# A change to a kernel

A Trainium2 kernel in Tile. Each change is traced through the code before it is run; then its result is given, and at the end why.

## The inputs

From the reference program:

~~~python
D_MODEL = 2048
BATCH = 1
SEQ = 256
DEPTH = 1
HEAD_DIM = 64
N_Q_HEADS = 16
N_KV_HEADS = 2
GQA_GROUP = N_Q_HEADS // N_KV_HEADS
ATTN_WIDTH = N_Q_HEADS * HEAD_DIM
KV_WIDTH = N_KV_HEADS * HEAD_DIM
WINDOW = 128
BLOCK = 128
MIX_WIDTH = D_MODEL
CONV_WIDTH = MIX_WIDTH - ATTN_WIDTH
CONV_GROUP_SIZE = 64
N_CONV_GROUPS = CONV_WIDTH // CONV_GROUP_SIZE
CONV_KERNEL = 31
IN_WIDTH = ATTN_WIDTH + 2 * KV_WIDTH + 2 * CONV_WIDTH
D_FF = 5632
LN_EPS = 1e-5
DEEPNORM_ALPHA = (2.0 * DEPTH) ** 0.25
DEEPNORM_BETA = (8.0 * DEPTH) ** -0.25
ATTN_SCALE = 1.0 / math.sqrt(HEAD_DIM)
kernel_name = "hymba_swa_sink_conformer_conv_macaron_deepnorm"
_drawn_inputs = setup_inputs
def setup_inputs(seed: int = 0) -> dict:
    key = jax.random.key(seed)
    ks = jax.random.split(key, 24)
    L = DEPTH
    nrm = lambda k, shape, s: jax.random.normal(k, shape, jnp.float32) * s
    gain = lambda k, n: 1.0 + nrm(k, (L, n), 0.02)
    return {
        "x": nrm(ks[0], (BATCH, SEQ, D_MODEL), 1.0),
        "ffn1_w_gate": nrm(ks[1], (L, D_MODEL, D_FF), D_MODEL ** -0.5),
        "ffn1_w_up": nrm(ks[2], (L, D_MODEL, D_FF), D_MODEL ** -0.5),
        "ffn1_w_down": nrm(ks[3], (L, D_FF, D_MODEL), D_FF ** -0.5 * DEEPNORM_BETA),
        "ln1_g": gain(ks[4], D_MODEL),
        "ln1_b": nrm(ks[5], (L, D_MODEL), 0.02),
        "w_in": nrm(ks[6], (L, D_MODEL, IN_WIDTH), D_MODEL ** -0.5),
        "b_in": nrm(ks[7], (L, IN_WIDTH), 0.02),
        "attn_sinks": nrm(ks[8], (L, N_Q_HEADS), 0.5),
        "conv_dw_w": nrm(ks[9], (L, CONV_KERNEL, CONV_WIDTH), CONV_KERNEL ** -0.5),
        "conv_dw_b": nrm(ks[10], (L, CONV_WIDTH), 0.02),
        "conv_ln_g": gain(ks[11], CONV_WIDTH),
        "conv_ln_b": nrm(ks[12], (L, CONV_WIDTH), 0.02),
        "w_out": nrm(ks[13], (L, MIX_WIDTH, D_MODEL), MIX_WIDTH ** -0.5 * DEEPNORM_BETA),
        "b_out": nrm(ks[14], (L, D_MODEL), 0.02),
        "ln2_g": gain(ks[15], D_MODEL),
        "ln2_b": nrm(ks[16], (L, D_MODEL), 0.02),
        "ffn2_w_gate": nrm(ks[17], (L, D_MODEL, D_FF), D_MODEL ** -0.5),
        "ffn2_w_up": nrm(ks[18], (L, D_MODEL, D_FF), D_MODEL ** -0.5),
        "ffn2_w_down": nrm(ks[19], (L, D_FF, D_MODEL), D_FF ** -0.5 * DEEPNORM_BETA),
        "ln3_g": gain(ks[20], D_MODEL),
        "ln3_b": nrm(ks[21], (L, D_MODEL), 0.02),
    }
def setup_inputs(seed=0):
    import zlib
    import numpy as np
    out = dict(_drawn_inputs(seed))
    spreads = {}
    factors = {'ln1_g': 2.81,
     'b_in': 6.866,
     'attn_sinks': 48.72,
     'conv_dw_b': 6.252,
     'conv_ln_g': 102.507,
     'conv_ln_b': 102.192,
     'b_out': 29.601,
     'ln2_g': 2.712,
     'ln2_b': 2.874,
     'ln3_g': 23.669,
     'ln3_b': 22.844,
     'ln1_b': 5.714}
    for name, (base, spread) in spreads.items():
        noise = np.random.default_rng([zlib.crc32(name.encode()), seed]).standard_normal(out[name].shape)
        drawn = base * np.exp(spread * noise) if base else spread * noise
        out[name] = __import__('jax').numpy.asarray(drawn.astype(out[name].dtype))
    for name, factor in factors.items():
        out[name] = (out[name] * factor).astype(out[name].dtype)
    return out
~~~

## The kernel

This version passes the check below. Parts that the changes do not touch are left out, as marked.

~~~python
import math
from contextlib import ExitStack
import concourse.bass as bass
import concourse.tile as tile
from concourse import mybir
from concourse._compat import with_exitstack
from concourse.masks import make_identity
F32 = mybir.dt.float32
F32R = mybir.dt.float32r
BF16 = mybir.dt.bfloat16
I32 = mybir.dt.int32
AF = mybir.ActivationFunctionType
ALU = mybir.AluOpType
AX = mybir.AxisListType
PSUM = bass.MemoryType.PSUM
P = 128
D = 2048
S = 256
DFF = 5632
KT = D // P
JT = DFF // P
PARTS = ((0, 12), (12, 28), (28, 44))
KINDS = ("CSCSCC", "CSCCSCCC", None)
BLOCKS = {"S": 7, "C": 4}
UP = ((0, "S"), (2, "C"), (3, "C"), (1, "S"), (4, "C"), (5, "C"), (6, "C"), (7, "C"))
SUMMED = (0, 1)
JG = 2
NC_ = D // 512
HD = 64
NT = 8
CK = 31
ALPHA = 2.0 ** 0.25
SCALE = 1.0 / math.sqrt(HD)
EPS = 1e-5
NEG = -1e30
RSQRT_SEED = float(0x5F3759DF)
RAW_BUFS = 4
RING = 8
LEAD = 7
SKEW = 6
BEHIND = 7
LAST = 8
BC = 6
ORDER = "ccqqccqqccqqcc"
CAP = 1.6
FILL = 4.0
CONV_AT = (1, 3, 1)
HB = 5
TURNS = 4
WARM = 15
POOL_FIRST = (2, 3)
POOL_SPLITS = range(8, 76)
ZB = 5
LN_AT = (
# ... lines 55 to 57 left out
ATT = ((1, 1, 3, 3, 6, 8, 9), (1, 2, 4, 4, 6, 8, 9))
ENGINES = {getattr(mybir.EngineType, e) for e in ("PE", "DVE", "Activation", "Pool", "SP")}
class Steps:
    def __init__(self, nc, pool, sources, head, pooled, xT, x_raw, xcat):
        self.nc, self.pool, self.sources, self.head, self.pooled = nc, pool, sources, head, pooled
        self.xT, self.x_raw, self.xcat = xT, x_raw, xcat
        self.loaded = self.open = self.whole = self.done = self.used = self.now = 0
        self.jobs, self.ready, self.pending, self.sets = [], {}, [], 0
        self.later, self.background, self.backlog = [], None, 0.0
        self.most = len(sources)
        n = KT // 2
        self.order = [g * n + t for t in range(TURNS) for g in range(2)]
        self.order += [g * n + t for g in range(2) for t in range(TURNS, n)]
    def get_x(self, k0, nk):
        k = slice(k0, k0 + nk)
        src = self.xT[k0 // 2].rearrange("p (k n) -> p k n", k=2)
        self.nc.sync.dma_start(self.x_raw[:, k], src)
        self.jobs.append((None, self.x_raw[:, k], self.xcat[:, k]))
    def get(self, raw, n, at, width):
        src = self.sources[n][:, at : at + width] if n >= 4 else self.head[n, at // 512]
        self.nc.sync.dma_start(raw[:, at : at + width], src)
        self.jobs.append((n, raw[:, at : at + width], at))
    def raw(self):
        n = self.loaded
        self.loaded += 1
        self.open += 1
        return self.pool.tile([P, 1024], F32, tag="raw", name=f"raw{n}", bufs=RAW_BUFS)
# ... lines 85 to 105 left out
    def load_set(self, n):
        raws = [self.raw(), self.extra.tile([P, 1024], F32, tag="rawx", name=f"rawx{n}", bufs=2)]
        self.sets += 1
        self.loaded += 3
        for raw, src in zip(raws, self.sources[n][0]):
            self.nc.sync.dma_start(raw, src)
        self.jobs += [(n, raws, self.first), (n + 3, raws, self.rest)]
    def upper(self, n, raw):
        pair = [self.pool.tile([P, 1024], F32R, tag=t, name=f"{t}{n}", bufs=RING) for t in ("hi", "lo")]
# ... lines 115 to 119 left out
        def lower():
            for x_, hi, lo in parts:
                self.nc.vector.tensor_tensor(out=lo, in0=x_, in1=hi.bitcast(F32), op=ALU.subtract)
            self.vector(1.16, 1.3)
            self.ready[n] = pair
            while self.whole in self.ready:
                self.whole += 1
        return lower
    def flush(self, most=9):
        while most > 0 and self.pending:
            self.pending.pop(0)()
            most -= 1
    def first(self, n, raws):
        raws.append(self.upper(n, raws[0]))
    def rest(self, last, raws):
# ... lines 135 to 139 left out
        t = [self.act.tile([P, 512], F32, tag="bc", name=f"sum{n}", bufs=BC) for _ in range(2)]
# ... lines 141 to 150 left out
        def ended():
            three()
            self.open -= 1
            self.sets -= 1
            self.load()
        self.pending = [one, two, ended]
    def split(self):
        nc = self.nc
        if not self.jobs:
            return self.flush()
        n, raw, at = self.jobs.pop(0)
        if callable(at):
            at(n, raw)
            self.load()
        elif n is None:
            nc.scalar.copy(at[:, :, 0, :], raw)
            nc.vector.tensor_tensor(out=at[:, :, 1, :], in0=raw, in1=at[:, :, 0, :].bitcast(F32), op=ALU.subtract)
        else:
            if n not in self.ready:
                self.ready[n] = [
                    self.pool.tile([P, 1024], F32R, tag=t, name=f"{t}{n}", bufs=RING) for t in ("hi", "lo")
                ]
            cols = slice(at, at + raw.shape[1])
            hi, lo = (t[:, cols] for t in self.ready[n])
            nc.scalar.copy(hi, raw)
            self.flush()
            eng = nc.gpsimd if n in self.pooled else nc.vector
            eng.tensor_tensor(out=lo, in0=raw, in1=hi.bitcast(F32), op=ALU.subtract)
            if eng is nc.vector:
                self.vector(1.16, 1.3)
            if cols.stop == 1024:
                self.whole = n + 1
        while self.jobs and self.jobs[0][0] == "free":
            self.jobs.pop(0)
            self.open -= 1
            self.load()
    def ahead(self, most):
        while most > 0 and self.jobs:
            n = self.jobs[0][0]
            if n is not None and n >= min(self.used + LEAD, self.done + RING, self.most):
                self.flush(most)
                break
            self.split()
            most -= 1
    def take(self):
        n = self.used
        self.used += 1
        while n >= self.whole:
            if self.pending:
                self.flush(1)
            else:
                self.split()
        return self.ready.pop(n)
    def release(self):
        self.done += 1
    def until(self, n=None):
        self.most = len(self.sources) if n is None else self.used + n
    def at(self, delay, work, after=False):
        self.later.append((self.now + delay, after, work))
    def vector(self, us, ready=0.0):
        self.backlog = max(self.backlog, ready) + us
    def tensor(self, us):
        self.backlog = max(0.0, self.backlog - us)
    def tick(self, us):
        self.tensor(us)
        if self.background is not None:
            self.background()
    def step(self, us=2.6):
        self.now += 1
        self.tensor(us)
        for after in (False, True):
            due = [x for x in self.later if x[0] <= self.now and x[1] == after]
            self.later = [x for x in self.later if not (x[0] <= self.now and x[1] == after)]
            for x in due:
                x[2]()
            if not after:
                self.ahead(2)
        if self.background is not None:
            self.background()
# ... lines 230 to 233 left out
):
    nc = tc.nc
    const = ctx.enter_context(tc.tile_pool(name="const", bufs=1))
    small = ctx.enter_context(tc.tile_pool(name="small", bufs=4))
    wpool = ctx.enter_context(tc.tile_pool(name="wpool", bufs=1))
    act = ctx.enter_context(tc.tile_pool(name="act", bufs=1))
    dram = ctx.enter_context(tc.tile_pool(name="dram", bufs=2, space=bass.MemoryType.DRAM))
    psA = ctx.enter_context(tc.tile_pool(name="psA", bufs=2, space=PSUM))
    psB, psC = (ctx.enter_context(tc.tile_pool(name=n, bufs=2, space=PSUM)) for n in ("psB", "psC"))
    xcat = act.tile([P, KT, 2, S], F32R, tag="xcat", name="xcat0")
    sources = []
    def add_set(kind, both):
        sources.extend(both if kind == "C" else [(both, n) for n in range(4)])
    def down_order(n):
        half = n // 2
        order = [(c, t) for c in range(NC_) for t in range(half)]
        if n <= NT:
            return order
        return sorted(order, key=lambda x_: (x_[0] // 2, x_[0] < 2 and x_[1] >= half - 2, x_[0], x_[1]))
    def add_ffn(wu, wd):
        for (j0, j1), kinds in zip(PARTS, KINDS):
            for g in range(j0 // JG, j1 // JG, 2):
                if g == 0:
                    sources.extend(wu[g + i, q, h] for i in range(2) for q in range(4) for h in range(2))
# ... lines 258 to 260 left out
            if kinds is None:
                sources.extend(wd[c, j0 // 4 + t // 2, t % 2] for c, t in down_order(j1 - j0))
                continue
            for c in range(0, NC_, 2):
                for t, kind in enumerate(kinds, j0 // 2):
                    add_set(kind, [wd[c + i, t // 2, t % 2] for i in range(2)])
    add_ffn(wu1, wd1)
# ... lines 268 to 278 left out
    xt = act.tile([P, 2, D], F32, tag="xt", name="xt")
    st = Steps(nc, wpool, sources, head, pooled, xT, xt.rearrange("p b (k n) -> p (b k) n", n=S), xcat)
    st.load()
    ones = act.tile([P, 1024], BF16, tag="z", name="ones", bufs=ZB)
    nc.vector.memset(ones[:, :256], 1.0)
    idle = psA.tile([P, 2, 512], F32, tag="gu", name="idle")
    for _ in range(WARM):
        nc.tensor.matmul(idle[:, 0, :256], ones[:, :P], ones[:, :256], start=True, stop=True)
    ident = const.tile([P, P], F32, name="ident")
    make_identity(nc, ident)
    mask = const.tile([P, 3 * P], BF16, name="mask")
    nc.gpsimd.memset(mask, 0.0)
    for lo_, base, mult, step in ((0, 0, 1, -1), (P, -1, -1, 1), (2 * P, 0, 1, -1)):
        nc.gpsimd.affine_select(
            out=mask[:, lo_ : lo_ + P], in_=mask[:, lo_ : lo_ + P], compare_op=ALU.is_ge,
            fill=NEG, base=base, pattern=[[step, P]], channel_multiplier=mult,
        )
    bias = const.tile([P, 26], F32, name="bias")
    cw_sb = const.tile([P, NT, CK], F32, name="cw_sb")
    cp_sb = const.tile([P, 3, NT], F32, name="cp_sb")
    psink = const.tile([P, NT, 2, 2], F32, name="psink")
    nsink = const.tile([P, NT, 2, 2], F32, name="nsink")
    def load_constants():
        nc.sync.dma_start(bias, b_in)
        nc.sync.dma_start(cw_sb, cw)
        nc.sync.dma_start(cp_sb, cpar)
        nc.sync.dma_start(
            psink, sinks.rearrange("t b h -> (t b h)").partition_broadcast(P).rearrange("p (t b h) -> p t b h", t=NT, b=2)
        )
        nc.gpsimd.tensor_scalar(out=nsink, in0=psink, scalar1=-1.0, scalar2=None, op0=ALU.mult)
        nc.gpsimd.tensor_scalar(out=bias[:, 18:], in0=bias[:, 18:], scalar1=0.5, scalar2=None, op0=ALU.mult)
        nc.gpsimd.tensor_scalar(out=cw_sb, in0=cw_sb, scalar1=0.5, scalar2=None, op0=ALU.mult)
    def load_tokens(b):
        nc.sync.dma_start(xt[:, b], x[b * P : (b + 1) * P, :])
        st.at(4, lambda: nc.scalar.mul(xt[:, b], xt[:, b], ALPHA))
    def row_chunk(r, c, name):
        t = act.tile([P, 512], F32, tag="bc", name=name, bufs=BC)
        nc.sync.dma_start(t, rows[r, c * 512 : (c + 1) * 512].partition_broadcast(P))
        return t
    waiting = []
    def settle():
        if waiting:
            waiting.pop(0)()
    def evacuate(ps, b, c, factor, stats, stay=False, at=0):
        width = ps.shape[1]
        x_ = xt[:, b, c * 512 + at : c * 512 + at + width]
        y = ps if stay else x_
        nc.vector.scalar_tensor_tensor(out=y, in0=ps, scalar=factor, in1=x_, op0=ALU.mult, op1=ALU.add)
        st.vector(0.66, 0.3)
        if stats is not None:
            settle()
            w = 512 * NC_ // stats[b].shape[1]
            for g in range(0, width, w):
                nc.vector.bn_stats(out=stats[b][:, (512 * c + at + g) // w, :], in_=y[:, g : g + w])
    def new_stats(name, parts=1):
        tiles = [small.tile([P, NC_ * (1 + b), 6], F32, tag=f"st{b}", name=f"{name}{b}", bufs=1) for b in range(2)]
        return [t[:, : NC_ * (parts if b else 1)] for b, t in enumerate(tiles)]
    def rsqrt(var, y, between=()):
        v = small.tile([P, 1], F32, tag="rs_v", name="rs_v")
        w = small.tile([P, 1], F32, tag="rs_w", name="rs_w")
        t = small.tile([P, 1], F32, tag="rs_t", name="rs_t")
# ... lines 340 to 345 left out
        for _ in range(3):
            if between:
                between.pop(0)()
            nc.vector.tensor_scalar(out=t, in0=y, scalar1=y, scalar2=w, op0=ALU.mult, op1=ALU.mult)
            nc.vector.tensor_scalar(out=y, in0=t, scalar1=1.5, scalar2=y, op0=ALU.add, op1=ALU.mult)
    def norm_to_features(b, stats, par, gcol, xc):
# ... lines 352 to 354 left out
        def turn(c):
            if c % 2 == 0:
                tps.append(psA.tile([P, 2, 4, P], F32, tag="gu", name=f"tp{b}_{c}"))
            tp = tps[c // 2][:, c % 2]
            for k in range(4):
                nc.tensor.transpose(tp[:, k], zs[c][:, k * P : (k + 1) * P], ident)
        def scale(c):
            tp = tps[c // 2][:, c % 2]
            k4, cols = slice(4 * c, 4 * c + 4), slice(b * P, (b + 1) * P)
            full = zs[c].rearrange("p (k n) -> p k n", k=4)
            for k in range(4):
                g, be = (lnp[:, gcol + n, 4 * c + k : 4 * c + k + 1] for n in range(2))
                nc.scalar.activation(full[:, k], tp[:, k], AF.Identity, scale=g, bias=be)
            nc.scalar.copy(xc[:, k4, 0, cols], full)
            waiting.append(lambda: nc.vector.tensor_tensor(
                out=xc[:, k4, 1, cols], in0=full, in1=xc[:, k4, 0, cols].bitcast(F32), op=ALU.subtract
            ))
        def centre(c):
            zs[c] = act.tile([P, 512], F32, tag="z", name=f"z{b}_{c}", bufs=ZB)
            nc.vector.scalar_tensor_tensor(
                out=zs[c], in0=xt[:, b, c * 512 : (c + 1) * 512], scalar=mv[:, 0:1],
                in1=rp.to_broadcast([P, 512]), op0=ALU.subtract, op1=ALU.mult,
            )
        parts = {"z": centre, "t": turn, "s": scale, "l": lambda c: settle(), "w": lambda c: st.until()}
        if b == 0:
            st.until(behind)
        nc.vector.bn_aggr(out=mv, in_=stats[b].rearrange("p c s -> p (c s)"))
        rsqrt(mv[:, 1:2], r, waiting)
        rp = (psB, psC)[b].tile([P, 512], F32, tag="acc", name=f"rp{b}")[:, 0:1]
        nc.vector.tensor_copy(rp, r)
        for at, plan in LN_AT[b].items():
            at += behind - SKEW if b == 1 and at >= SKEW else 0
            for late, names in enumerate(plan.split("|")):
                for name in names.split():
                    work = lambda part=parts[name[0]], c=int(name[1:] or 0): part(c)
                    work() if at == 0 else st.at(at, work, late == 1)
    def residuals(par, row, more, eng, start, every):
        def scale():
            for b in range(2):
                nc.vector.tensor_scalar(
                    out=par[:, b, 3:4], in0=par[:, b, 2:3], scalar1=ALPHA, scalar2=None, op0=ALU.mult
                )
                nc.vector.tensor_scalar(
                    out=par[:, b, 1:2], in0=par[:, b, 0:1], scalar1=par[:, b, 3:4], scalar2=-1.0,
                    op0=ALU.mult, op1=ALU.mult,
                )
        st.at(start, scale)
        for c in range(NC_):
            at = start + 1 + c * every
            def get(c=c, at=at):
# ... lines 405 to 416 left out
                for n, x_ in enumerate(work):
                    st.at(5 + n, x_, True)
            st.at(at, get, True)
    def norm_to_rows(b, stats, par, gb, store, kept):
        mv, r = par[:, b, 0:2], par[:, b, 2:3]
# ... lines 422 to 424 left out
        def parts(c):
            at = 0
            for y in ins[c]:
                yield y, slice(at, at + y.shape[1])
                at += y.shape[1]
        def scaled(c):
            for y, cols in parts(c):
                nc.vector.scalar_tensor_tensor(
                    out=y, in0=y, scalar=mv[:, 0:1], in1=gb[c][0][:, cols], op0=ALU.subtract, op1=ALU.mult
                )
        def last(c):
            for y, cols in parts(c):
                nc.vector.scalar_tensor_tensor(
                    out=ys[c][:, cols], in0=y, scalar=r, in1=gb[c][1][:, cols], op0=ALU.mult, op1=ALU.add
                )
            store(b, c, ys[c], nc.sync)
        if b == 0:
            scaled(0)
            rsqrt(mv[:, 1:2], r, [lambda c=c: scaled(c) for c in range(1, NC_)])
        else:
            s = small.tile([P, 1], F32, tag="rs_v", name="rs_s")
            w = small.tile([P, 1], F32, tag="rs_w", name="rs_w")
            t = small.tile([P, 1], F32, tag="rs_t", name="rs_t")
            y = small.tile([P, 1], F32, tag="rs_y", name="rs_y")
# ... lines 449 to 452 left out
            nc.vector.reciprocal(y, s)
            nc.gpsimd.tensor_scalar(out=t, in0=y, scalar1=y, scalar2=w, op0=ALU.mult, op1=ALU.mult)
            nc.gpsimd.tensor_scalar(out=r, in0=t, scalar1=1.5, scalar2=y, op0=ALU.add, op1=ALU.mult)
            nc.gpsimd.tensor_tensor(out=ys[0], in0=ys[0], in1=gb[0][0], op=ALU.mult)
            nc.scalar.mul(ys[0], ys[0], r)
            nc.gpsimd.tensor_tensor(out=ys[0], in0=ys[0], in1=gb[0][1], op=ALU.add)
        if b == 0:
            for c in range(NC_):
# ... lines 461 to 466 left out
    def mm3(ps, s_hi, s_lo, m_hi, m_lo, start, stop):
        nc.tensor.matmul(ps, s_hi, m_hi, start=start, stop=False)
        nc.tensor.matmul(ps, s_hi, m_lo, start=False, stop=False)
        nc.tensor.matmul(ps, s_lo, m_hi, start=False, stop=stop)
    def block(x_, k, b):
        return x_[:, k, b * P : (b + 1) * P] if x_.shape[2] == S else x_[:, 2 * k + b]
    def token_mm(ps, lhs, k0, t, nk, b, w):
        for q in range(2):
            k = 2 * t + q
            x_ = [block(y, k0 + k, b) for y in lhs]
            n = slice(q * 512, (q + 1) * 512)
            mm3(ps, *x_, w[0][:, n], w[1][:, n], k == 0, k == nk - 1)
    def token_mm_part(ps, lhs, t, nk, b, w, low):
        for q in range(2):
            k = 2 * t + q
            at = (slice(None), k, slice(b * P, (b + 1) * P))
            n = slice(q * 512, (q + 1) * 512)
            if low:
                nc.tensor.matmul(ps, lhs[1][at], w[0][:, n], start=False, stop=k == nk - 1)
            else:
                nc.tensor.matmul(ps, lhs[0][at], w[0][:, n], start=k == 0, stop=False)
                nc.tensor.matmul(ps, lhs[0][at], w[1][:, n], start=False, stop=False)
    def token_group(xc, skew):
        lhs = (xc[:, :, 0, :], xc[:, :, 1, :])
        ps = [(psB, psC)[b].tile([P, 512], F32, tag="acc", name=f"grp{b}") for b in range(2)]
        held = []
        for b in range(2 if skew else 0):
            for t in range(skew):
# ... lines 495 to 497 left out
                if t > 0:
                    token_mm_part(ps[b], lhs, t - 1, KT, b, held[t - 1], True)
                    if b == 1:
                        st.release()
                if t == skew - 1:
                    token_mm_part(ps[b], lhs, t, KT, b, held[t], True)
                    if b == 1:
                        st.release()
# ... lines 506 to 513 left out
    def first_groups(xc, done, begun):
        lhs = (xc[:, :, 0, :], xc[:, :, 1, :])
        both = [[p.tile([P, 512], F32, tag="acc", name=f"grp{b}") for b, p in enumerate((psB, psC))]]
        gu = psA.tile([P, 2, 512], F32, tag="gu", name="grp")
# ... lines 518 to 551 left out
    def begin(ps, lhs, w):
        for i, (x_, y) in enumerate(((0, 0), (1, 0), (0, 1))):
            for b in range(2):
                nc.tensor.matmul(
                    ps[b], lhs[x_][:, 0, b * P : (b + 1) * P], w[y][:, :512], start=i == 0, stop=False
                )
    def tokens_by_pairs(lhs, k0, nk, factor):
        half = nk // 2
        for c in range(NC_):
            sums = [psB.tile([P, 512], F32, tag="acc", name=f"acc{b}") for b in range(2)]
# ... lines 562 to 575 left out
    def tokens_by(lhs, k0, nk, factor, stats, finish, kept=None, lag=0):
# ... lines 577 to 580 left out
        for n, (c, t) in enumerate(order):
            if t == 0:
                sums[c] = [psB.tile([P, 512], F32, tag="acc", name="acc0")]
                if kept is not None and c in (1, 2):
                    gu = psA.tile([P, 2, 512], F32, tag="gu", name="acc1")
                    sums[c].append(gu[:, 0])
                    halves.append(gu[:, 1, :256])
                else:
                    sums[c].append(psC.tile([P, 512], F32, tag="acc", name="acc1"))
# ... lines 590 to 597 left out
            while len(held) > behind:
                c1, t1, w1 = held.pop(0)
                token_mm(sums[c1][1], lhs, k0, t1, nk, 1, w1)
                st.release()
# ... lines 602 to 606 left out
        for n, (c, t, w) in enumerate(held):
            if kept is not None and n == skew - 2:
                for h, ps in enumerate(halves):
                    for _, t, w in held[n:]:
                        for q in range(2):
# ... lines 612 to 614 left out
                            mm3(ps, *x_, w[0][:, m], w[1][:, m], k == nk - 4, k == nk - 1)
                    evacuate(ps, 1, c, factor, stats, True, h * 256)
                for _ in range(2):
                    st.release()
# ... lines 619 to 630 left out
    def by_sums(kinds, blocks, out, shared):
        one, seven = (p.tile([P, 512], F32, tag="acc", name="sum") for p in (psB, psC))
        mid = psA.tile([P, 2, 512], F32, tag="gu", name="sum")
        two, four = (p.tile([P, 512], F32, tag="acc", name="sum") for p in (psB, psC))
        end = psA.tile([P, 2, 512], F32, tag="gu", name="sum")
        bank = {1: one, 7: seven, 5: mid[:, 0], 6: mid[:, 1], 2: two, 4: four, 3: end[:, 0], 0: end[:, 1]}
        final = kinds.rindex("S")
        uses = {k: kinds.count("S") for k in (1, 5, 6, 7)}
        uses |= {k: kinds.count("S") + 2 * kinds.count("C") for k in (2, 3, 4)} | {0: 2 * kinds.count("C")}
        left = dict(uses)
        def product(k, x_, w, half):
            cols = slice(half * 512, (half + 1) * 512)
            left[k] -= 1
            mm3(bank[k], *x_, w[0][:, cols], w[1][:, cols], left[k] == uses[k] - 1, left[k] == 0)
        for n, kind in enumerate(kinds):
            if kind == "S":
                at = lambda name, n=n: blocks(n, name)
                u = [st.take() for _ in range(2)]
                product(1, at("11"), u[0], 0)
                product(5, at("S1"), u[1], 0)
                product(6, at("S2"), u[1], 1)
                u.append(st.take())
                product(7, at("S3"), u[2], 0)
                st.step(2.7)
                product(2, at("12"), u[0], 1)
                st.release()
                st.release()
                product(3, at("S4"), u[2], 1)
                st.release()
                u.append(st.take())
                product(4, at("22"), u[3], 0)
                st.release()
                if n == final:
                    shared(bank)
                st.step(2.0)
                continue
            for i, (p, q) in enumerate(((2, 4), (3, 0))):
                w = st.take()
                for k, row in ((p, "1"), (q, "2")):
                    for half in range(2):
                        product(k, blocks(n, row + "12"[half]), w, half)
                st.release()
                if n == len(kinds) - 1:
                    for k, at in ((p, (0, i)), (q, (1, i))):
                        out(at, bank[k])
                st.step()
    def down_by_sums(hh, hl, kinds, factor):
        firsts = [sum(BLOCKS[k] for k in kinds[:t]) for t in range(len(kinds))]
        places = {
            "S": ("11", "22", "12", "S1", "S2", "S3", "S4"),
            "C": ("21", "11", "22", "12"),
        }
        def blocks(t, name):
            n = firsts[t] + places[kinds[t]].index(name)
            return hh[:, n], hl[:, n]
        for c in range(0, NC_, 2):
            ys = {(i, j): xt[:, 1 - i, (c + j) * 512 : (c + j + 1) * 512] for i in range(2) for j in range(2)}
            def add(out, ps, other):
                nc.vector.scalar_tensor_tensor(out=out, in0=ps, scalar=factor, in1=other, op0=ALU.mult, op1=ALU.add)
                st.vector(0.66, 0.3)
            def shared(bank, ys=ys):
                tmp = [act.tile([P, 512], F32, tag="z", name="part", bufs=ZB) for k in range(4)]
                nc.scalar.mul(tmp[0], bank[1], factor)
                add(tmp[1], bank[6], tmp[0])
                add(tmp[3], bank[5], tmp[1])
                add(ys[1, 1], bank[5], ys[1, 1])
                add(tmp[2], bank[7], tmp[1])
                for n, (at, k) in enumerate((((0, 0), 0), ((0, 1), 3), ((1, 0), 2), ((1, 1), 2))):
                    st.at(n + 2, lambda y=ys[at], t=tmp[k]: nc.vector.tensor_tensor(
                        out=y, in0=y, in1=t, op=ALU.add
                    ), True)
            by_sums(kinds, blocks, lambda at, ps, ys=ys: add(ys[at], ps, ys[at]), shared)
    def ffn(xc, tag, skew, begun, prepare, finish, kept=None):
        with tc.tile_pool(name=f"ffn{tag}", bufs=2) as pool:
            st.extra, st.act = pool, act
            lhs = (xc[:, :, 0, :], xc[:, :, 1, :])
            xs = pool.tile([P, len(SUMMED), 2, 4, P], F32R, tag="xs", name="xs", bufs=1)
            def sums_of(n):
                k = 2 * SUMMED[n]
                full = act.tile([P, 2, 2, P], F32, tag="z", name="full", bufs=ZB)
                part = act.tile([P, 4, P], F32, tag="z", name="sums", bufs=ZB)
                both = [x_[:, k : k + 2].bitcast(F32) for x_ in lhs]
                nc.vector.tensor_tensor(
                    out=full.rearrange("p k b n -> p k (b n)"), in0=both[0], in1=both[1], op=ALU.add
                )
                block_sums(part, [full[:, 0, 0], full[:, 0, 1], full[:, 1, 0], full[:, 1, 1]])
                nc.scalar.copy(xs[:, n, 0], part)
                nc.vector.tensor_tensor(out=xs[:, n, 1], in0=part, in1=xs[:, n, 0].bitcast(F32), op=ALU.subtract)
            def block_sums(out, x_):
                for o, y, z, op in (
                    (out[:, 0], x_[0], x_[2], ALU.add), (out[:, 2], x_[1], x_[0], ALU.subtract),
                    (out[:, 1], out[:, 0], x_[1], ALU.subtract), (out[:, 3], x_[3], out[:, 1], ALU.subtract),
                ):
                    nc.vector.tensor_tensor(out=o, in0=y, in1=z, op=op)
            def up_blocks(n, name):
                t = UP[n][0]
                if name[0] == "S":
                    return [xs[:, SUMMED.index(t), i, int(name[1]) - 1] for i in range(2)]
                k, b = 2 * t + int(name[1]) - 1, 2 - int(name[0])
                return [x_[:, k, b * P : (b + 1) * P] for x_ in lhs]
            for part, ((j0, j1), kinds) in enumerate(zip(PARTS, KINDS)):
                n = j1 - j0
                ends = part == len(PARTS) - 1
                count = 2 * n if kinds is None else sum(BLOCKS[k] for k in kinds)
                hh, hl = (pool.tile([P, count, P], F32R, tag=t, name=f"{t}{part}", bufs=1) for t in ("hh", "hl"))
                gated = []
                def gate(g, b, ps):
                    if not gated:
                        gated.append(pool.tile([P, 4, 4, 2, 32], F32, tag="ht", name="ht"))
                    f = slice(2 * (g % 2), 2 * (g % 2) + 2)
                    sl = pool.tile([P, JG * P], F32, tag="sl", name="sl")
                    nc.scalar.activation(sl, ps[:, : JG * P], AF.Silu)
                    sides = [x_.rearrange("p (f j n) -> p f j n", f=2, j=4) for x_ in (sl, ps[:, JG * P :])]
                    nc.vector.tensor_tensor(out=gated[0][:, f, :, b], in0=sides[0], in1=sides[1], op=ALU.mult)
                def group(g, ps):
                    for b in range(2):
                        gate(g, b, ps[b])
                    if g % 2:
                        st.at(1, lambda g=g, ht=gated.pop(): turn(g // 2, ht), True)
                def turn(g, ht, hh=hh, hl=hl, kinds=kinds):
                    hr = pool.tile([P, 4, 2 * P], F32, tag="ht", name="hr")
                    nc.vector.transpose(hr.rearrange("p f n -> p (f n)"), ht.rearrange("p f j b n -> p (f j b n)"))
                    st.vector(1.2)
                    far = dram.tile([4, 32, 4, 2 * P], F32, tag="far", name="far")
                    def write():
                        for t in range(4):
                            nc.sync.dma_start(far[:, :, t].rearrange("f r n -> r f n"), hr[32 * t : 32 * t + 32])
                    def read():
                        hf = pool.tile([P, 8 * P], F32, tag="ht", name="hf")
                        nc.sync.dma_start(hf, far.rearrange("f r t n -> (f r) (t n)"))
                        st.at(4, lambda: split(hf), True)
                    def parted(at, src):
                        hi, lo = (x_[:, at : at + src.shape[1]] for x_ in (hh, hl))
                        if len(src.shape) == 4:
                            hi, lo = (x_.rearrange("p k (t i) -> p k t i", t=4) for x_ in (hi, lo))
                        nc.scalar.copy(hi, src)
                        nc.vector.tensor_tensor(out=lo, in0=src, in1=hi.bitcast(F32), op=ALU.subtract)
                    def split(hf):
                        full = hf.rearrange("p (t k i) -> p k t i", t=4, k=8)
                        if kinds is None:
                            return parted(8 * g, full)
                        for t in range(2):
                            kind = kinds[2 * g + t]
                            at = sum(BLOCKS[k] for k in kinds[: 2 * g + t])
                            some = full[:, 4 * t : 4 * t + 4]
                            if kind == "C":
                                parted(at, some)
                                continue
                            sums = act.tile([P, 4, P], F32, tag="z", name="sums", bufs=ZB)
                            view = sums.rearrange("p k (t i) -> p k t i", t=4)
                            block_sums(view, [some[:, k] for k in range(4)])
                            parted(at, some[:, 1:])
                            parted(at + 3, sums)
                    st.at(1, write, True)
                    st.at(2, read, True)
                def pair(g):
                    tmp = []
                    def add(out, ps, other):
                        nc.vector.tensor_tensor(out=out, in0=ps, in1=other, op=ALU.add)
                        st.vector(0.66, 0.3)
                    def shared(bank):
                        tmp.extend(act.tile([P, 512], F32, tag="z", name="part", bufs=ZB) for k in range(4))
                        nc.scalar.copy(tmp[0], bank[1])
                        add(tmp[1], bank[6], tmp[0])
                        add(tmp[2], bank[5], tmp[1])
                        add(tmp[1], bank[7], tmp[1])
                        add(tmp[3], bank[5], tmp[1])
                    def out(at, ps):
                        y = tmp[{(0, 0): 0, (0, 1): 2, (1, 0): 1, (1, 1): 3}[at]]
                        add(y, ps, y)
                        gate(g + at[1], 1 - at[0], y)
                    by_sums("".join(kind for _, kind in UP), up_blocks, out, shared)
                    st.at(1, lambda ht=gated.pop(): turn((g + 1 - j0 // JG) // 2, ht), True)
                g = j0 // JG
                if part == 0:
                    if xc is xcat:
                        first_groups(xc, group, lambda: [
                            st.at(2 * m + 1, lambda m=m: sums_of(m), True) for m in range(len(SUMMED))
                        ])
                        begun()
                    else:
                        group(0, token_group(xc, skew))
                        begun()
                        for m in range(len(SUMMED)):
                            st.at(2 * m + 2, lambda m=m: sums_of(m), True)
                        group(1, token_group(xc, 0))
                    g = 2
                while g < j1 // JG:
                    pair(g)
                    g += 2
                if kinds is not None:
                    down_by_sums(hh, hl, kinds, 0.5)
                    continue
                st.at(6, lambda: prepare(pool))
                stats = new_stats(f"st{tag}", 1 if kept is None else 2)
                tokens_by((hh, hl), 0, n, 0.5, stats, lambda b: finish(b, stats), kept)
    def params(name):
        return small.tile([P, 2, 4], F32, tag=name, name=name, bufs=1)
    lnp = const.tile([P, 4, KT], F32, name="lnp")
    const.tile([P, 40], F32, name="fill")
    def begun1():
        load_constants()
        nc.sync.dma_start(lnp, ln_cols)
        for b in range(2):
            st.at(8 + 4 * b, lambda b=b: load_tokens(b))
    x1 = act.tile([P, KT, 2, S], F32R, tag="xcat", name="xcat1")
    par1, par2, par3 = params("par1"), params("par2"), params("par3")
    ffn(xcat, "1", 0, begun1, lambda pool: None, lambda b, s: norm_to_features(b, s, par1, 0, x1))
    x2 = mixer(tc, nc, locals())
    rows3, kept = [], {}
    eps = small.tile([P, 1], F32, tag="eps", name="eps", bufs=1)
    nc.gpsimd.memset(eps, EPS)
    def prepare3(pool):
        nc.scalar.activation(small.tile([P, 1], F32, tag="rs_v", name="rs_s"), eps, AF.Sqrt)
        for c in range(NC_):
            g = act.tile([P, 512], F32, tag="z", name=f"g3{c}", bufs=ZB)
            nc.sync.dma_start(g, rows[5, c * 512 : (c + 1) * 512].partition_broadcast(P))
            rows3.append((g, row_chunk(6, c, f"b3{c}")))
    def store(b, c, y, queue):
        queue.dma_start(out[b * P : (b + 1) * P, c * 512 : (c + 1) * 512], y)
# ... lines 851 to 854 left out
def mixer(tc, nc, env):
    act, small, st = env["act"], env["small"], env["st"]
# ... lines 857 to 861 left out
    with tc.tile_pool(name="mix", bufs=1) as pool:
        mh = pool.tile([P, 2 * NT, S], F32R, name="mh")
        ml = pool.tile([P, 2 * NT, S], F32R, name="ml")
        cv = pool.tile([P, NT, S], F32, name="cv")
        bk = act.tile([P, 512], F32, tag="bc", name="bk", bufs=BC)
        nc.sync.dma_start(bk, env["b_tok"].partition_broadcast(P))
        grp = env["token_group"](x1, SKEW)
        kvq = pool.tile([P, 2, 512], F32, name="kvq")
        kT = pool.tile([P, S], F32, name="kT")
        qTs = {t: pool.tile([P, S], F32, tag="qT", name="qT", bufs=3) for t in range(2)}
# ... lines 872 to 874 left out
        def turn_first():
            tq = psA.tile([P, 2, 512], F32, tag="gu", name="tq")
# ... lines 877 to 887 left out
        st.at(1, turn_first)
        env["residuals"](env["par1"], 0, 2, nc.gpsimd, 3, 8)
        def features(ps):
            for half in range(2):
# ... lines 892 to 905 left out
        def joined(ps, out, bias_col=None):
            part = pool.tile([P, S], F32, tag="sg", name="part", bufs=2)
            nc.scalar.copy(part, ps[:, S:])
            taps(FILL)
            if bias_col is None:
                nc.vector.tensor_tensor(out=out, in0=ps[:, :S], in1=part, op=ALU.add)
            else:
                nc.vector.scalar_tensor_tensor(
                    out=out, in0=ps[:, :S], scalar=bias_col, in1=part, op0=ALU.add, op1=ALU.add
                )
            st.vector(0.45, 0.9)
        hcs = [pool.tile([P, CK - 1 + S], F32, name=f"hc{i}") for i in range(HB)]
        for hc in hcs:
            nc.gpsimd.memset(hc[:, : CK - 1], 0.0)
        lanes, todo, starts = [[], []], [], []
        def start(lane, i, hc, taps_, ends):
            acc = psC.tile([P, 512], F32, tag="acc", name="conv")[:, :S]
            last = len(taps_) - 1 if ends else None
            lane.extend((k, n == 0, n == last, i, hc, acc) for n, k in enumerate(taps_))
            return acc
        def fill(lane, other):
            if todo:
                i, hc = todo.pop(0)
                starts.append(i)
                start(lane, i, hc, range(CK), True)
            elif len(starts) == NT and len(other) > 3:
                half = [x_[0] for x_ in other[:-1]][len(other) // 2 :]
                i, hc = other[0][3:5]
                other[:] = [x_ for x_ in other if x_[0] not in half]
                acc = start(lane, i, hc, half, False)
                starts.append(lambda: nc.vector.tensor_tensor(out=cv[:, i], in0=acc, in1=cv[:, i], op=ALU.add))
        def taps(cap=CAP):
            for lane, other in zip(lanes, lanes[::-1]):
                if not lane:
                    fill(lane, other)
            active = [lane for lane in lanes if lane]
            while active and st.backlog < cap:
                for lane in active:
                    tap(*lane.pop(0))
                st.vector((0.52, 0.82)[len(active) - 1])
                active = [lane for lane in active if lane]
            if not any(lanes) and len(starts) > NT:
                starts.pop()()
        def tap(k, first, last, i, hc, acc):
            out, x_, w = cv[:, i] if last else acc, hc[:, k : k + S], cw_sb[:, i, k : k + 1]
            if not first:
                nc.vector.scalar_tensor_tensor(out=out, in0=x_, scalar=w, in1=acc, op0=ALU.mult, op1=ALU.add)
            elif k == 0:
                nc.vector.tensor_scalar(
                    out=out, in0=x_, scalar1=w, scalar2=cp_sb[:, 0, i : i + 1], op0=ALU.mult, op1=ALU.add
                )
            else:
                nc.vector.tensor_scalar(out=out, in0=x_, scalar1=w, scalar2=None, op0=ALU.mult)
        def gate(i, ps):
            sg = pool.tile([P, S], F32, tag="sg", name="sg", bufs=2)
            joined(ps, ps[:, :S])
            nc.scalar.activation(sg, ps[:, :S], AF.Tanh, bias=bias[:, 18 + i : 19 + i], scale=0.5)
            return sg
        def glu(i, ps, sg):
            hc = hcs[i % HB]
            joined(ps, ps[:, :S], bias[:, 10 + i : 11 + i])
            nc.vector.scalar_tensor_tensor(
                out=hc[:, CK - 1 :], in0=sg, scalar=1.0, in1=ps[:, :S], op0=ALU.add, op1=ALU.mult
            )
            st.vector(0.42)
            todo.append((i, hc))
        spans = [slice(0, P), slice(P, 3 * P)]
        def attend(i):
            qT = qTs.pop(i)
            sc = psA.tile([P, 2, 512], F32, tag="gu", name="sc")
            rows = [slice(h * HD, (h + 1) * HD) for h in range(2)]
            for h, r in enumerate(rows):
                nc.tensor.matmul(sc[:, h, :P], qT[r, :P], kT[r, :P], start=True, stop=True)
            for h, r in enumerate(rows):
                nc.tensor.matmul(sc[:, h, P : 3 * P], qT[r, P:], kT[r, :], start=True, stop=True)
            mx, se, sk = (sc[:, :, 3 * P + n : 3 * P + n + 2].rearrange("p h b -> p b h") for n in (0, 2, 4))
            nm = small.tile([P, 2, 2], F32, tag="nm", name="nm")
            sm = small.tile([P, 2, 2], F32, tag="sm", name="sm")
            pr = pool.tile([P, 2, 3 * P], F32, tag="pr", name="pr", bufs=2)
            pT = pool.tile([P, 2, 3 * P], F32, tag="pT", name="pT", bufs=2)
# ... lines 986 to 1002 left out
            def exps():
                for h in range(2):
                    for b in range(2):
                        nc.scalar.activation(
                            pr[:, h, spans[b]], sc[:, h, spans[b]], AF.Exp, bias=nm[:, b, h : h + 1], scale=SCALE,
                            accum_out=sm[:, b, h : h + 1],
                        )
                nc.scalar.activation(se, sk, AF.Exp)
            def shares():
                nc.vector.tensor_tensor(out=sm, in0=se, in1=sm, op=ALU.add)
                nc.vector.reciprocal(sm, sm)
                st.vector(0.4, 0.5)
            def divide():
                for h in range(2):
                    for b in range(2):
                        nc.scalar.mul(pr[:, h, spans[b]], pr[:, h, spans[b]], sm[:, b, h : h + 1])
            def turn():
                tp = psA.tile([P, 2, 512], F32, tag="gu", name="tp")
                for h in range(2):
                    for n in range(3):
                        nc.tensor.transpose(
                            tp[:, h, n * P : (n + 1) * P], pr[:, h, n * P : (n + 1) * P], ident
                        )
                nc.scalar.copy(pT, tp[:, :, : 3 * P])
                st.tensor(0.7)
                tps.append(tp)
            def values():
                o = tps[0][:, :, 3 * P :]
                st.tensor(0.9)
                rows = [slice(h * HD, (h + 1) * HD) for h in range(2)]
                for n, (ob, vb, start, stop) in enumerate(((0, 0, True, True), (1, 0, True, False), (1, 1, False, True))):
                    for h, r in enumerate(rows):
                        nc.tensor.matmul(o[r, ob], v[vb][:, r], pT[:, h, n * P : (n + 1) * P], start=start, stop=stop)
            def keep():
                o = tps[0][:, :, 3 * P :]
                m = [x_[:, i].rearrange("p (b n) -> p b n", b=2) for x_ in (mh, ml)]
                nc.scalar.copy(m[0], o)
                nc.vector.tensor_tensor(out=m[1], in0=o, in1=m[0].bitcast(F32), op=ALU.subtract)
                st.vector(0.4, 1.0)
            for n, (work, after) in zip(
                ATT[i % 2], ((most, False), (exps, True), (shares, False), (divide, True), (turn, False), (values, False), (keep, False))
            ):
                st.at(n, work, after)
        st.background = taps
        nconv, nq = 0, 2
        for kind in ORDER:
            ps = psB.tile([P, 512], F32, tag="acc", name=f"in_{kind}")
            features(ps)
            if kind == "c":
                sg = gate(nconv, ps)
                st.step(1.13)
                ps = psB.tile([P, 512], F32, tag="acc", name="in_a")
# ... lines 1055 to 1057 left out
            else:
                qTs[nq] = pool.tile([P, S], F32, tag="qT", name="qT", bufs=3)
# ... lines 1060 to 1065 left out
        def channel_norm(b):
            tk = psA.tile([P, 2, 512], F32, tag="gu", name="tk")
            cst = small.tile([P, 2, 6], F32, tag="cst", name="cst")
            mv = small.tile([P, 2], F32, tag="mv", name=f"cmv{b}")
            r = small.tile([P, 1], F32, tag="cr", name=f"cr{b}")
# ... lines 1071 to 1074 left out
            def normed():
                for c in range(2):
                    nc.vector.bn_stats(out=cst[:, c], in_=tk[:, c])
                nc.vector.bn_aggr(out=mv, in_=cst.rearrange("p c s -> p (c s)"))
                env["rsqrt"](mv[:, 1:2], r)
                for c in range(2):
                    nc.vector.tensor_scalar(
                        out=cv[:, 4 * c : 4 * c + 4, blk[b]], in0=tk[:, c].rearrange("p (i n) -> p i n", i=4),
                        scalar1=mv[:, 0:1], scalar2=r, op0=ALU.subtract, op1=ALU.mult,
                    )
            def swish():
                zt = psA.tile([P, 2, 512], F32, tag="gu", name="zt")
                for i in range(NT):
                    nc.tensor.transpose(zt[:, i // 4, (i % 4) * P : (i % 4 + 1) * P], cv[:, i, blk[b]], ident)
                for c in range(2):
                    sw = act.tile([P, 4, P], F32, tag="z", name="sw", bufs=ZB)
                    for n in range(4):
                        i = 4 * c + n
                        nc.scalar.activation(
                            sw[:, n], zt[:, c, n * P : (n + 1) * P], AF.Silu,
                            bias=cp_sb[:, 2, i : i + 1], scale=cp_sb[:, 1, i : i + 1],
                        )
# ... lines 1097 to 1101 left out
        def conv_end():
            if any(lanes) or todo:
                return taps()
            st.background = None
            channel_norm(0)
            st.at(CONV_AT[2], lambda: channel_norm(1))
        st.background = conv_end
# ... lines 1109 to 1114 left out
        x2 = act.tile([P, KT, 2, S], F32R, tag="xcat", name="xcat2")
# ... lines 1116 to 1119 left out
def _layout(inputs):
    import numpy as np
    f = {k: np.asarray(v) for k, v in inputs.items()}
    x = f["x"][0]
    def cols(w, n):
        return halves(w.reshape(KT, P, n, P).transpose(2, 1, 0, 3).reshape(n, P, KT * P))
    def halves(w):
        return w.reshape(w.shape[:-1] + (2, 1024)).swapaxes(-2, -3)
    def rows_of(w):
        n = w.shape[0] // (4 * P)
        m = w.shape[1] // 512
        return w.reshape(n, 4, P, m, 512).transpose(3, 0, 2, 1, 4).reshape(m, n, P, 2048)
    def steps_of(w):
        return halves(rows_of(w))
    def turned(w):
        return w.reshape(JT // 4, 4, 4, 32, D).swapaxes(1, 2).reshape(DFF, D)
    def up(g, u):
        both = [w.reshape(D, JT // JG, 1, JG * P) for w in (g, u)]
        return steps_of(np.concatenate(both, axis=2).reshape(D, 2 * DFF))
    heads = np.stack([np.arange(NT), np.arange(NT) + NT], axis=1)
# ... lines 1140 to 1179 left out
def kernel(**inputs):
# ... lines 1181 to 1185 left out
    for name, a in _layout(inputs).items():
        a = np.ascontiguousarray(a)
        arrays[f"in_{name}"] = a
        args.append(nc.dram_tensor(f"in_{name}", a.shape, mybir.dt.from_np(a.dtype), kind="ExternalInput").ap())
    args.append(nc.dram_tensor("out_0", (S, D), F32, kind="ExternalOutput").ap())
# ... lines 1191 to 1196 left out
~~~

## The check

Each version is built for the chip and then run in the instruction-level simulator with its race detector on. The run must end, and the outputs must be finite and agree with the reference within bounds. A version can fail by a data race, a semaphore race, a deadlock, NaN or inf, wrong values, a read of memory that it has not written, or a refusal by the build. The simulator fills memory that was never written with NaN and refuses most reads of bytes that still belong to an earlier tile. Tile gives a tile its slot at its first write; tiles of one tag take their slots in the order in which the code first writes them, while other ready work may be reordered; a deadlock over slots is found when the kernel is built. The race detector takes semaphore waits and drains, with what follows from them, as order. Queue order serves between TensorE's matmuls and transposes, except in the row-tile case below; on another engine it does not order a compute instruction's write after an earlier compute instruction's read, whatever the distance. It also counts as data races, when nothing orders them, two engines on one PSUM bank and 32-partition quadrant, reads included; two matmuls from different row tiles of one tiling mode into one bank and quadrant; and two Pool instructions in which different Q7 cores both read or both write the same 16 partitions, the cores being counted from each operand's start partition. A wait on an engine's compute instruction covers its earlier compute instructions. Most reads of SBUF or PSUM bytes last written under another tensor's name are refused, padding included.

## Change 1, to the kernel above

~~~diff
--- before.py
+++ after.py
@@ -734,17 +734,17 @@
                 count = 2 * n if kinds is None else sum(BLOCKS[k] for k in kinds)
                 hh, hl = (pool.tile([P, count, P], F32R, tag=t, name=f"{t}{part}", bufs=1) for t in ("hh", "hl"))
                 gated = []
-                def gate(g, b, ps):
+                def gate(g, b, ps, sl):
                     if not gated:
                         gated.append(pool.tile([P, 4, 4, 2, 32], F32, tag="ht", name="ht"))
                     f = slice(2 * (g % 2), 2 * (g % 2) + 2)
-                    sl = pool.tile([P, JG * P], F32, tag="sl", name="sl")
-                    nc.scalar.activation(sl, ps[:, : JG * P], AF.Silu)
                     sides = [x_.rearrange("p (f j n) -> p f j n", f=2, j=4) for x_ in (sl, ps[:, JG * P :])]
                     nc.vector.tensor_tensor(out=gated[0][:, f, :, b], in0=sides[0], in1=sides[1], op=ALU.mult)
                 def group(g, ps):
                     for b in range(2):
-                        gate(g, b, ps[b])
+                        sl = pool.tile([P, JG * P], F32, tag="sl", name="sl")
+                        nc.scalar.activation(sl, ps[b][:, : JG * P], AF.Silu)
+                        gate(g, b, ps[b], sl)
                     if g % 2:
                         st.at(1, lambda g=g, ht=gated.pop(): turn(g // 2, ht), True)
                 def turn(g, ht, hh=hh, hl=hl, kinds=kinds):
@@ -784,7 +784,7 @@
                     st.at(1, write, True)
                     st.at(2, read, True)
                 def pair(g):
-                    tmp = []
+                    tmp, places = [], {(0, 0): 0, (0, 1): 2, (1, 0): 1, (1, 1): 3}
                     def add(out, ps, other):
                         nc.vector.tensor_tensor(out=out, in0=ps, in1=other, op=ALU.add)
                         st.vector(0.66, 0.3)
@@ -796,11 +796,18 @@
                         add(tmp[1], bank[7], tmp[1])
                         add(tmp[3], bank[5], tmp[1])
                     def out(at, ps):
-                        y = tmp[{(0, 0): 0, (0, 1): 2, (1, 0): 1, (1, 1): 3}[at]]
+                        y = tmp[places[at]]
                         add(y, ps, y)
-                        gate(g + at[1], 1 - at[0], y)
+                    def silus():
+                        for y in tmp:
+                            nc.scalar.activation(y[:, : JG * P], y[:, : JG * P], AF.Silu)
+                    def gates():
+                        for at, k in places.items():
+                            gate(g + at[1], 1 - at[0], tmp[k], tmp[k][:, : JG * P])
+                        st.at(1, lambda ht=gated.pop(): turn((g - j0 // JG) // 2, ht), True)
                     by_sums("".join(kind for _, kind in UP), up_blocks, out, shared)
-                    st.at(1, lambda ht=gated.pop(): turn((g + 1 - j0 // JG) // 2, ht), True)
+                    st.at(1, silus)
+                    st.at(2, gates, True)
                 g = j0 // JG
                 if part == 0:
                     if xc is xcat:
~~~

### Trace

1. The diff, hunk by hunk.
 - Hunk 1: `gate(g, b, ps, sl)` now receives `sl`. The `sl` tile (tag "sl", pool bufs 2, [P, 256] F32) and its Silu move into `group`.
 - Hunk 2: `pair` gains `places`, mapping four output places to `tmp` indices 0, 2, 1, 3.
 - Hunk 3: `out` only adds its bank onto `tmp` (tag "z", ZB = 5). `silus` applies Silu in place to columns 0:256 of the four `tmp` tiles. `gates` multiplies into the "ht" tile and schedules `turn`. After `by_sums`, `silus` is set at delay 1 and `gates` at delay 2 (after), in place of `turn` at delay 1. Downstream this moves `hr`, `far`, `hf` and the writes of `hh`/`hl`.

2. `group`. For each b it writes `sl` from `ps[b][:, : JG * P]`, and `gate` reads `sl` and `ps[b][:, 256:]`. The same instructions come out as before, except that for b = 0 the "ht" tile() call now follows the `sl` call. Slots go by first write, and the first write of "ht" is still the multiply. This hunk leaves the behaviour as it was.

3. Operands in `pair`. ScalarE reads and writes SBUF F32 in place over an identical range, one element for one element. The multiply reads `tmp[k][:, :256]` and `tmp[k][:, 256:]`, both in SBUF and both starting at partition 0, and writes "ht" in SBUF. These are legal for VectorE and ScalarE. Each `tmp` tile has been written in full by `shared` and `out` under its own name. The order VectorE add, ScalarE Silu, VectorE multiply follows from the dependencies on the tile, which are tracked.

4. Indices. `out` with at = (i, j) used `gate(g + j, 1 - i, ...)`, and `gates` uses `gate(g + at[1], 1 - at[0], ...)` with the same map. (0,0) gives tmp 0, (0,1) gives 2, (1,0) gives 1, (1,1) gives 3. All four quarters of "ht" are filled: f 0:2 and 2:4, each for b 0 and 1. The index of `turn` was (g + 1 - j0 // JG) // 2 and is now (g - j0 // JG) // 2. For part 0, g = 2 gives 1 both ways and g = 4 gives 2 both ways. For part 1, g = 6 with base 6 gives 0 both ways. All bases (0, 6, 14) and all g here are even, so the index agrees.

5. Do the deferred closures see the names of the next part? `gated`, `j0`, `gate` and `turn` are rebound in each pass over `PARTS`. After the last pair of part 0 comes `down_by_sums`, with `for c in range(0, NC_, 2)` over six kinds of two steps each: 24 steps. `gates` runs two steps in and its `turn` three steps in, so both see the values of their own part. `g` is the parameter of `pair`. Closed.

6. "z" slots. `by_sums` calls `shared` at the last S. For UP, the kinds are S C C S C C C C, so that is n = 3, after 2 + 2 + 2 steps and one more: 7 steps into the next pair. The previous pair's `gates` is issued 2 steps in, so its four `tmp` tiles have their last readers issued before the next four are first written. A `split` with an S (group 1 of part 0) now takes its `sums` after those four, as the fifth slot. `parted` reads it and frees it without needing a later tile. No cycle follows.

7. Timing of the chain after a pair. Let N be `st.now` when `by_sums` returns. `step` does `self.now += 1` and runs what has `x[0] <= self.now`.
 - Before: `turn` at N+1; `write` at delay 1, N+2; `read` at delay 2, N+3; `st.at(4, lambda: split(hf), True)` gives `split` at N+7.
 - After: `silus` at N+1; `gates` at N+2; its `st.at(1, ...)` puts `turn` at N+3; `write` at N+4; `read` at N+5; `split` at N+9.
 Work added during a step has a delay of at least 1 and is not in the `due` list of that step, so nothing runs sooner. The question is whether every reader of the blocks that `split` writes is still issued after N+9.

8. Readers in part 0. PARTS[0] = (0, 12), kinds "CSCSCC". `while g < j1 // JG` with limit 6 runs pair(2) and pair(4). The last `turn` has index 2, and its `split` does `kind = kinds[2 * g + t]`: kinds[4] and kinds[5], both "C". The first `at` is 4 + 7 + 4 + 7 = 22, so `parted(22, ...)` writes `hh[:, 22:26]` and the next writes 26:30.
 `down_by_sums` begins at N with c = 0. Steps per kind: "S" has `st.step(2.7)` and `st.step(2.0)`, and "C" has one `st.step()` for each of two values of i. So each kind has two.
 - n = 0 (C): N to N+2.
 - n = 1 (S): to N+4.
 - n = 2 (C): to N+6.
 - n = 3 (S): to N+8.
 - n = 4 (C), i = 0: `w = st.take()`, then `product(k, blocks(n, row + "12"[half]), w, half)` for k = 2 and 4, rows "1" and "2". Only then comes `st.step()`, to N+9.

9. Which blocks are these? `firsts[4]` = 22 and `places["C"]` = ("21", "11", "22", "12"), so the four products read `hh` and `hl` at 23, 25, 22 and 24. They are issued at N+8. The copies and subtractions that write 22:26 are issued during the step to N+9, after them. Before the change `split` ran in the step to N+7, so the writes preceded the same products.

10. Could anything else advance `now` and bring `split` forward? In the printed code only `step` increments it; `take`, `flush`, `split`, `ahead`, `tick` and `release` do not. Lines 85 to 105 of Steps are left out and are not relied on. Nothing printed suggests an extra increment inside `take`.

11. What do the early products find? `hh0` and `hl0` have bufs=1 in pool "ffn1", the first FFN pool, and blocks 0:22 have been written by groups 0 and 1. Blocks 22:26 have no write under this tile's name. A dependency tracker can order a read only after writes already issued; the later write becomes one that waits for the read. So the matmuls read bytes never written in this tile, on every schedule.

12. Remaining places. For group 1 of part 0, `split` is at N+9 of pair(2), and pair(4) still has seven steps to run before its end at N+16, so it comes before any down product. Part 1: kinds "CSCCSCCC", last group kinds[6:8], first read after 12 steps, N+12, later than N+9. Part 2 goes to `tokens_by`, partly left out; the first failure is earlier, so it is not needed. "ht" slots: `hf` is last read at N+9 and the next "ht" tile is written at N+18, which is in order.

13. Weighing. Indices, operands and slots hold. The two added steps move `split` from N+7 to N+9, while the first consumer of its blocks in the first FFN's part 0 stands at N+8. The forecast is a read of `hh`/`hl` blocks 22 to 25 before any write, certain and met first. A NaN further on would be only its consequence.

Verdict before the run: it reads memory that it has not written, or goes out of bounds (chance of passing: 3 in 100).

### Result

The version read memory that it had not written, or went out of bounds.

~~~text
RuntimeError: Attempt to read data for sbuf tensor hh0_145 (id: 26) accessed memory that's uninitialized
~~~

## Trying a fix

Steps 7 to 9 and 11 found it: `hh0_145` is part 0's `hh0`, whose blocks 22 to 25 the products at N+8 read before `split` writes them at N+9. A repair must return `split` to N+7; shortening the new chain does so without moving readers.

~~~diff
--- before.py
+++ after.py
@@ -805,8 +805,8 @@
                         for at, k in places.items():
                             gate(g + at[1], 1 - at[0], tmp[k], tmp[k][:, : JG * P])
-                        st.at(1, lambda ht=gated.pop(): turn((g - j0 // JG) // 2, ht), True)
+                        turn((g - j0 // JG) // 2, gated.pop())
                     by_sums("".join(kind for _, kind in UP), up_blocks, out, shared)
-                    st.at(1, silus)
-                    st.at(2, gates, True)
+                    silus()
+                    st.at(1, gates, True)
                 g = j0 // JG
                 if part == 0:
~~~

The four Silus are issued at N, after the step that follows the last `out`; `gates` and `turn` come at N+1, so `write`, `read` and `split` return to N+2, N+3 and N+7, ahead of the products at N+8. The four "z" tiles get their last readers at N+1, before `shared` or `prepare` needs slots. The "ht" order stays. A small risk remains in left-out parts of `Steps` and `tokens_by`. Chance of passing: 91 in 100.

The patched version passed the check.

The run confirms that the uninitialized read is gone and that the check finds no other fault at the patched version's timings; the patched version was not run on a chip. The patch cures the fault. The Silus lose their one-step delay; they still precede the multiplies by a step. The cause's "must return `split` to N+7" is too strict: N+8 would do, since that step ends before the products. The forecast's remaining risk concerned left-out lines.

## Why change 1 failed

The deciding rule comes from the code and the dependency tracking: a read can wait only for writes issued before it. Before the change `split` ran in the step to N+7, one step ahead of the step that ends before the products, and that order of issue protected them. A chip run was not made, but the program holds no order putting the write first, so its matmuls would take whatever bytes lay there and give wrong sums.

The trace in hindsight. Steps 7 to 9 and 11 decided it, and they hold. The other counts of step 12 also hold: N+12 for the first read of part 1's last group, and N+18 for the next "ht" tile.

Step 10 partly rested on left-out lines 85 to 105 of `Steps`, taken not to advance `now`; the failing run and the pass of the patched version agree with that. The failing run settles the tile and the part. It does not print the block range. It shows nothing of the "z" and "ht" slot arguments of steps 6 and 12 beyond that the build ended, and the patched version has other timings for those slots.

To carry over. When a change adds delays to a chain of deferred work that ends in writing a tile, count the steps from the last producer to the final write, and compare them with the step at which the first consumer of those very blocks is issued; a tracker does not make a read wait for a write issued after it.
